# A change to a kernel

A Trainium2 kernel in raw Bass. Each change is traced through the code before it is run; then its result is given, and at the end why.

## The inputs

From the reference program:

~~~python
D_MODEL = 1024
BATCH = 1
SEQ = 1024
DEPTH = 1
DEC_BATCH = 1
DEC_SEQ = 64
PAST_LEN = 512
CHUNK = 64
D_MIX = D_MODEL
RW_WIDTH = D_MIX // 2
RW_HD = 64
RW_HEADS = RW_WIDTH // RW_HD
RW_W_RANK = 64
RW_A_RANK = 64
RW_G_RANK = 128
RW_COLS = 3 * RW_WIDTH + RW_W_RANK + RW_A_RANK + RW_G_RANK
RW_GN_EPS = 64e-5
DA_WIDTH = D_MIX - RW_WIDTH
DA_HEADS = 4
DA_HD = 64
DA_VD = 2 * DA_HD
DA_COLS = 3 * DA_WIDTH
DA_SCALE = 1.0 / math.sqrt(DA_HD)
ROT_DIM = DA_HD // 4
ROPE_THETA = 500000.0
Q_BLOCK = 128
IN_COLS = RW_COLS + DA_COLS
PEER_HEADS = 8
PEER_NKEYS = 128
PEER_N = PEER_NKEYS * PEER_NKEYS
PEER_DK = 256
PEER_HALF = PEER_DK // 2
PEER_TOPK = 16
PEER_BLOCK = 128
LN_EPS = 1e-5
ALPHA = (2.0 * DEPTH) ** 0.25
BETA = (8.0 * DEPTH) ** -0.25
kernel_name = 'hymba_rwkv7_diffattn_peer_stream_step'
~~~

The reference program's inputs, by name, type and shape:

~~~text
x_prompt: float32 [1, 1024, 1024]
x_sample: float32 [1, 64, 1024]
cache_k: float32 [1, 1, 512, 4, 128]
cache_v: float32 [1, 1, 512, 4, 128]
state_wkv: float32 [1, 1, 8, 64, 64]
state_shift: float32 [1, 1, 1, 1792]
ln_in_g: float32 [1024]
ln_in_b: float32 [1024]
w_in: float32 [1, 1024, 3328]
shift_mu: float32 [1, 1792]
rw_w0: float32 [1, 512]
rw_w2: float32 [1, 64, 512]
rw_a0: float32 [1, 512]
rw_a2: float32 [1, 64, 512]
rw_g2: float32 [1, 128, 512]
rw_kk: float32 [1, 512]
rw_ka: float32 [1, 512]
rw_rk: float32 [1, 8, 64]
rw_lnx_g: float32 [1, 512]
rw_lnx_b: float32 [1, 512]
da_lq1: float32 [1, 64]
da_lk1: float32 [1, 64]
da_lq2: float32 [1, 64]
da_lk2: float32 [1, 64]
da_subln_g: float32 [1, 128]
w_out: float32 [1, 1024, 1024]
ln1_g: float32 [1, 1024]
ln1_b: float32 [1, 1024]
peer_wq: float32 [1, 1024, 2048]
peer_subkeys: float32 [1, 8, 2, 128, 128]
peer_u: float32 [1, 16384, 1024]
peer_v: float32 [1, 16384, 1024]
ln2_g: float32 [1, 1024]
ln2_b: float32 [1, 1024]
~~~

## The kernel

This version passes the check below. Parts that the changes do not touch are left out, as marked.

~~~python
from contextlib import ExitStack
import math
import numpy as np
import concourse.bass as bass
from concourse import mybir
F32 = mybir.dt.float32
I32 = mybir.dt.int32
U32 = mybir.dt.uint32
ALU = mybir.AluOpType
ACT = mybir.ActivationFunctionType
AX = mybir.AxisListType
P = 128
D = 1024
KT = D // P
SEQ, DEC, PAST = 1024, 64, 512
CH = 64
HD = 64
RW = 512
NJ = RW // P
RW_COLS = 1792
DA = 512
ROT = 16
# ... lines 23 to 28 left out
PH, NK, TOPK = 8, 128, 16
SLOTS = PH * TOPK
SEG = 256
NCH = SEG // CH
NT = SEG // P
# ... lines 34 to 37 left out
QUAD = 32
EIGHTH = 8
MU, W0, A0, KKW, KAW, RKW, LXG, LXB, SHIFT, SUBG = 0, 14, 18, 22, 26, 30, 34, 38, 42, 56
NPAR = 57
ROW_A, ROW_B = 4, 12
NCAND = ROW_A * TOPK + ROW_B * 4
NBLOCK = P + HD + 2 * P + 2 * CH + CH + 6 * CH + SEG + TOPK + QUAD + NPAR + P
LOW = -3.0e38
class Segment:
    def __init__(self, n, sample, start, width):
        self.n, self.sample, self.start, self.width = n, sample, start, width
        self.rows = min(width, P)
        self.tiles = (width + P - 1) // P
        self.chunks = width // CH
        self.last = sample or start + width == SEQ
# ... lines 53 to 71 stand in the diff
def merged(s):
    out = stage("embed", 1, [("main", "embed", s, 0)])[0]
    for j in range(NJ):
        *r, a = stage("pair", 1, [("main", k, s, j) for k in ("rwkv", "levels", "chunks")] + [("attn", "attn", s, j)])
        r = [x for y in r for x in y]
        late = len(r) - 4
        places = [0, 1, 2, 3] + [3 + (late - 3) * (i + 1) // (len(a) - 4) for i in range(len(a) - 4)]
# ... lines 79 to 86 stand in the diff
    return SLOTS // folds(g)
# ... lines 88 to 90 left out
    return sum(u_pieces(x) for x in range(g))
# ... lines 92 to 97 left out
def pieces_before(g):
    return sum(v_pieces(x) for x in range(g))
def fills(g):
    return QUAD // EIGHTH
# ... lines 102 to 109 stand in the diff
        return [("raw", 5, 0.5), ("shifted", 1, 4), ("decay", 1, 3), ("grams", 1, 2)]
    if kind == "levels":
        return [("level", 1.2, 0.7)] * 5
    if kind == "chunks":
        return [("p1", 0.7, 0.6), ("u", 0.7, 0.6), ("state", 0.7, 0.6)] * s.chunks + [("mean", 1, 1), ("variance", 1, 1.5), ("end", 1, 2)]
    if kind == "attn":
        steps = [("qkv", 4, 0.5), ("rope", 1, 1.5)]
        for t in range(s.tiles):
            n = len(maps(s, t))
# ... lines 119 to 127 stand in the diff
    left_v = [(q, c) for q in range(v_pieces(g - 1)) for c in range(2)] if g > 0 else []
# ... lines 129 to 153 left out
def ring_homes():
    wide_from = pieces_before(len(TILES) - 2) + BESIDE
    times = [0, 0, u_before(len(TILES)) // 2, u_before(len(TILES)) // 2]
    last, homes = [None] * 4, []
    for n in range(pieces_before(len(TILES))):
        half = n % 2 if n < wide_from else (n - wide_from) % 4
        times[half] += 1
        homes.append((half, times[half], last[half]))
        last[half] = n
    return homes
# ... lines 164 to 175 stand in the diff
            at = end
    for g in range(SEGMENTS[-1].first_tile, len(TILES) + 1):
        order += alternate(g)
    return order
class Tally:
    def __init__(self, eng, own):
        self.eng, self.own, self.seen, self.made = eng, own, {}, 0
    def next(self, sem, n=1):
        self.seen[sem.name] = self.seen.get(sem.name, 0) + n
        self.eng.wait_ge(sem, self.seen[sem.name])
    def rounds(self, sem, n=1):
# ... lines 187 to 189 left out
    def link(self, ins):
        self.made += 1
        ins.then_inc(self.own, 1)
        self.eng.wait_ge(self.own, self.made)
# ... lines 194 to 196 left out
def build(nc, ins, outs):
# ... lines 198 to 200 left out
    with ctx:
# ... lines 202 to 215 left out
        ident = part(P)
# ... lines 217 to 225 left out
        par = part(NPAR)
# ... lines 227 to 235 left out
        lora_wa = sb("lora_wa", [P, RW])
        lora_g = sb("lora_g", [P, RW])
        rope = sb("rope", [P, len(TILES), ROT])
        ln2 = sb("ln2", [P, 2, D])
        hT = sb("hT", [P, KT, SEG])
        mixT = sb("mixT", [P, KT, SEG])
        wts = sb("wts", [P, 2, KT, 3 * P])
        wl_al = sb("wl_al", [P, SEG])
        gate_in = sb("gate_in", [P, SEG])
# ... lines 245 to 248 left out
        idx_t = sb("idx_t", [P, 2, NT, P], I32)
        ring_u = sb("ring_u", [P, ROWS, D])
        ring_v = sb("ring_v", [P, ROWS, D])
        h1 = sb("h1", [P, 4, D])
# ... lines 253 to 261 left out
        top = [0]
        def carve(*shape):
# ... lines 264 to 268 left out
                return a
# ... lines 270 to 285 stand in the diff
        delta = carve(SEG)
        lw = carve(SEG)
        cum = carve(SEG)
        cumx = carve(SEG)
        a_t = carve(SEG)
# ... lines 291 to 294 left out
        top[0] = 0
# ... lines 296 to 301 left out
        top[0] = early_end
        rkv = carve(3, SEG)
        g_t = carve(SEG)
# ... lines 305 to 332 left out
        top[0] = 2 * NCAND + SLOTS * TOPK
# ... lines 334 to 336 left out
        qsT = carve(2, SEG)
        shift_rows = carve(P)[0:14, :]
        assert top[0] <= 3000
        top[0] = 3000
        scores = carve(NT, 2 * PH, NK)
        v16 = carve(NT, 2 * PH, TOPK)
        i16f = carve(2 * PH, TOPK)
        work = carve(NK)
        t16 = carve(NT, PH, TOPK)
# ... lines 346 to 351 left out
        top[0] = 0
        cand = carve(2, NCAND)
        hot = carve(SLOTS, TOPK)
        top[0] = 8900
        i16 = carve(NT, 2 * PH, TOPK).bitcast(U32)
        pos = carve(NT, PH, TOPK).bitcast(U32)
        posb = carve(4, PH * TOPK).bitcast(U32)
        skT = carve(2 * PH, NK)
        idx_f = carve(NT, SLOTS)
        top[0] = 9600
        lam_work = carve(HD)
        lam_in = carve(4, HD)
        pm = ctx.enter_context(nc.psum_tensor("pm", [P, 6, 512], F32))
# ... lines 365 to 376 left out
        S = {n: sem(n) for n in names}
# ... lines 378 to 381 left out
        def enter(eng, me, kind, s, j):
            place = {"embed": 0, "rwkv": 1 + j, "attn": 1, "project": 1 + NJ}[kind]
            attn = NJ * s.n + {"embed": 0, "rwkv": 0, "attn": j, "project": NJ}[kind]
            for other in ("sp", "act", "pe", "dve"):
                if other != me:
                    eng.wait_ge(S["bar_" + other], PER_SEG_MAIN * s.n + place + 1)
                    if attn:
                        eng.wait_ge(S["abar_" + other], attn)
        def leave(eng, me, chain="main"):
# ... lines 391 to 397 left out
        def interleave(mixing, u_part, v_part, extra):
            for kind, g, arg in order:
# ... lines 400 to 403 left out
                elif kind == "v":
                    v_part(g, *arg)
# ... lines 406 to 416 stand in the diff
            return slice(c * CH, c * CH + CH)
        def halves():
            return (slice(0, HD), slice(HD, P))
# ... lines 420 to 425 stand in the diff
            return range(3 * j, min(3 * j + 3, 2 * PH))
# ... lines 427 to 430 left out
        SETS = []
        for s in SEGMENTS:
# ... lines 433 to 444 stand in the diff
        def _(sp):
            tl = Tally(sp, None)
            loaded = [0]
# ... lines 448 to 454 stand in the diff
            sp.sem_inc(S["bar_sp"], 1)
            sp_steps = []
            for s in SEGMENTS:
# ... lines 458 to 464 stand in the diff
                    if s.n > 0:
                        tl.next(S["keys_found"])
                        load_set(set_number("embed", s, 0) + 1)
                    for t in range(s.tiles):
                        sp.dma_start(x_in[0:s.rows, t, :], x_rows(s, t)).then_inc(S[f"x_in{t}"], 16)
                        if t == 0:
                            for i, name in enumerate(("ln_in_g", "ln_in_b")):
                                sp.dma_start(ln_mix[:, i, :], ins[name].partition_broadcast(P)).then_inc(S["lnm_in"], 16)
# ... lines 473 to 482 left out
                    sp.sem_inc(S["bar_sp"], 1)
# ... lines 484 to 488 left out
                        sp.sem_inc(S["bar_sp"], 1)
# ... lines 490 to 497 left out
                        sp.sem_inc(S["bar_sp"], 1)
                elif kind == "attn":
# ... lines 500 to 508 left out
                    for t in range(s.tiles):
                        tl.next(S["roped"])
                        r = slice(s.start + t * P, s.start + t * P + s.rows)
                        sp.dma_start(out_k[0, 0, r, j, :], qk[0:s.rows, t, P:2 * P]).then_inc(S["kv_stored"], 16)
                        sp.dma_start(out_v[0, 0, r, j, :], vals[0:s.rows, s.past // P + t, :]).then_inc(S["kv_stored"], 16)
                    tl.next(S["kv_stored"], 32 * s.tiles)
                    tl.next(S["qkT_read"], 2 * s.tiles)
                    if not s.sample:
                        sp.dma_start(kt_d[j, :, s.past:s.past + s.width], keysT[:, s.past:s.past + s.width]).then_inc(S["kt_stored"], 16)
# ... lines 518 to 528 stand in the diff
                    if s.sample:
# ... lines 530 to 547 stand in the diff
            pool.memset(spread_w[:, :, :, :, :].rearrange("p a b c d -> p (a b c d)"), 0.0)
# ... lines 549 to 598 left out
        def _(act):
# ... lines 600 to 624 left out
            def extra(kind, g):
# ... lines 626 to 631 left out
                elif kind == "close":
# ... lines 633 to 635 left out
                    if g > 0:
# ... lines 637 to 642 stand in the diff
                        enter(act, "act", kind, s, j)
                        for t in range(s.tiles):
                            tl.next(S["mv"])
                            act.activation(sd1[0:s.rows], mv1[0:s.rows, 1:2], ACT.Sqrt, bias=eps_ln[0:s.rows, :]).then_inc(S["sd"], 1)
                            for i in range(2):
                                tl.next(S["t_full"])
                                act.activation(hT[:, 4 * i:4 * i + 4, sl(s, t)],
# ... lines 650 to 655 stand in the diff
# ... lines 656 to 658 left out
                        act.activation(gate_in[:, 0:s.width], gate_in[:, 0:s.width], ACT.Sigmoid)
# ... lines 660 to 676 stand in the diff
# ... lines 677 to 728 left out
                    elif kind == "attn":
# ... lines 730 to 743 left out
                        for t in range(s.tiles):
# ... lines 745 to 769 left out
                            act.activation(rms[0:r], ss[0:r], ACT.Sqrt, bias=eps_ln[0:r, :], scale=1.0 / P).then_inc(S["rms_ready"], 1)
                            yield "probs"
                            tl.next(S["oT_full"])
                            act.activation(mixT[:, NJ + j, sl(s, t)], pm[:, 4, P:P + r], ACT.Copy, scale=sub_scale[:, :]).then_inc(S["oT_read"], 1)
                            yield "out"
# ... lines 775 to 784 stand in the diff
                                tl.next(S["t_full"])
                                act.activation(hT[:, 4 * i:4 * i + 4, sl(s, t)],
                                               pm[:, 4 + i, :].rearrange("p (k n) -> p k n", n=P)[:, :, 0:s.rows],
# ... lines 788 to 807 stand in the diff
                            tl.next(S["shift_full"])
                            act.activation(shift_rows, pm[0:14, 4, 0:P], ACT.Copy).then_inc(S["shift_read"], 1)
                    elif kind == "topk":
                        tl.next(S["max_exp"])
                        act.activation(t16[0:s.rows, j], t16[0:s.rows, j], ACT.Exp).then_inc(S["exp_ready"], 1)
# ... lines 813 to 823 stand in the diff
# ... lines 824 to 827 left out
        def _(pe):
# ... lines 829 to 831 left out
            pe.sem_inc(S["bar_pe"], 1)
            def dense(out, lhs, rhs, more=False):
# ... lines 834 to 842 stand in the diff
                                         ident[0:s.rows, 0:s.rows])
                    x.then_inc(S["t_full"], 1)
# ... lines 845 to 873 left out
            def extra(kind, g):
                if kind == "open" and g > 0:
# ... lines 876 to 881 left out
                    else:
# ... lines 883 to 888 stand in the diff
                        enter(pe, "pe", kind, s, j)
# ... lines 890 to 897 stand in the diff
                            dense(pm[:, 2 + x, 0:s.width], lambda k: column(k0, x)[:, k, :], lambda k: hT[:, k, 0:s.width]
                                  ).then_inc(S["lora_full"], 1)
                        leave(pe, "pe")
# ... lines 901 to 917 stand in the diff
# ... lines 918 to 969 left out
                    elif kind == "chunks":
# ... lines 971 to 996 left out
                        if s.last:
# ... lines 998 to 1008 stand in the diff
                        k0 = set_number("attn", s, j)
                        pe.wait_ge(S[f"w{k0 % 2}"], weights_in(k0))
                        for t in range(s.tiles):
                            dense(pm[0:s.rows, 3 + t, 0:3 * P], lambda k: hT[:, k, sl(s, t)],
                                  lambda k: wts[:, k0 % 2, k, :]).then_inc(S["qkv_full"], 1)
# ... lines 1014 to 1024 left out
                        for t in range(s.tiles):
# ... lines 1026 to 1054 left out
                            pe.transpose(pm[:, 4, P:P + r], o_s[0:r], ident[0:r, 0:r]).then_inc(S["oT_full"], 1)
                            yield "out"
                        tl.next(S["oT_read"])
# ... lines 1058 to 1121 stand in the diff
            interleave({c: mixing(STEPS[c]) for c in STEPS}, u_part, v_part, extra)
        @block.vector
        def _(v):
# ... lines 1125 to 1139 left out
            def layer_norm(x, stats, mv, sd, r, gain, said, dev, ready, src=None):
                src = x if src is None else src
# ... lines 1142 to 1149 left out
            def shift(dst, src, w, mu, kept, tmp):
                tl.link(v.tensor_copy(src[:, 0:1], kept))
# ... lines 1152 to 1157 stand in the diff
                    row, slot = n % HALVES * PIECE + k, q * PIECE + k
# ... lines 1159 to 1186 left out
            def mixing(steps):
                for kind, s, j in steps:
# ... lines 1189 to 1203 left out
                    elif kind == "rwkv":
# ... lines 1205 to 1208 left out
                        if s.n == 0 and j == 0:
                            v.wait_ge(S["late_in"], 16 * 7)
# ... lines 1211 to 1217 stand in the diff
                            if x == 1:
# ... lines 1219 to 1280 left out
                    elif kind == "attn":
# ... lines 1282 to 1319 left out
                            yield "out"
# ... lines 1321 to 1332 stand in the diff
                            layer_norm(h1[0:s.rows, g % 4, :], st3, mv3, sd3, s.rows, ln_mix, S["mv"], S["sd"], S["h_ready"],
# ... lines 1334 to 1367 stand in the diff
                        p_flat = pos[0:r, t].rearrange("p h k -> p (h k)")
# ... lines 1369 to 1401 left out
def top16(v, tl, x, work, values, places):
    tl.link(v.max(values[:, 0:8], x))
    tl.link(v.max_index(places[:, 0:8], values[:, 0:8], x))
    tl.link(v.match_replace(work, values[:, 0:8], x, LOW))
    tl.link(v.max(values[:, 8:16], work))
    tl.link(v.max_index(places[:, 8:16], values[:, 8:16], work))
# ... lines 1408 to 1412 left out
    half = ROT // 2
    pos = np.concatenate([np.arange(SEQ), PAST + np.arange(DEC)]).astype(np.float32)
    inv = np.power(np.float32(THETA), -np.arange(half, dtype=np.float32) * np.float32(2.0 / ROT)).astype(np.float32)
    ang = pos[:, None] * inv[None, :]
    both = np.concatenate([np.cos(ang), np.sin(ang)], 1).astype(np.float32)
# ... lines 1418 to 1422 left out
    sets = [w_in[:, 3 * RW:3 * RW + 2 * P]]
# ... lines 1424 to 1441 left out
    parts = [np.eye(P), r == t, same, same / HD] + causal + [first] + lower
# ... lines 1443 to 1452 left out
    arrays, ins = {}, {}
    for name in _INS:
        arrays[f"in_{name}"] = np.ascontiguousarray(inputs[name])
        ins[name] = nc.dram_tensor(f"in_{name}", arrays[f"in_{name}"].shape, F32, kind="ExternalInput").ap()
# ... lines 1457 to 1465 left out
        ins[name] = nc.dram_tensor(f"in_{name}", arrays[f"in_{name}"].shape, F32, kind="ExternalInput").ap()
# ... lines 1467 to 1470 left out
~~~

## The check

Each version is built for the chip and then run in the instruction-level simulator with its race detector on. The run must end, and the outputs must be finite and agree with the reference within bounds. A version can fail by a data race, a semaphore race, a deadlock, NaN or inf, wrong values, a read of memory that it has not written, or a refusal by the build. The simulator fills memory that was never written with NaN and refuses most reads of bytes that still belong to an earlier tile. The race detector takes semaphore waits and drains, with what follows from them, as order. Queue order serves between TensorE's matmuls and transposes, except in the row-tile case below; on another engine it does not order a compute instruction's write after an earlier compute instruction's read, whatever the distance. It also counts as data races, when nothing orders them, two engines on one PSUM bank and 32-partition quadrant, reads included; two matmuls from different row tiles of one tiling mode into one bank and quadrant; and two Pool instructions in which different Q7 cores both read or both write the same 16 partitions, the cores being counted from each operand's start partition. A wait on an engine's compute instruction covers its earlier compute instructions. Most reads of SBUF or PSUM bytes last written under another tensor's name are refused, padding included.

## Change 1, to the kernel above

~~~diff
--- before.py
+++ after.py
@@ -53,19 +53,25 @@
         self.past = PAST if sample else start
         self.first_tile = n * NT
         self.pos = (SEQ if sample else start)
+        self.passes = [[t] for t in range(self.tiles)] if n == 0 else [list(range(self.tiles))]
 SEGMENTS = [Segment(i, False, i * SEG, SEG) for i in range(SEQ // SEG)] + [Segment(SEQ // SEG, True, 0, DEC)]
 TILES = [(s, t) for s in SEGMENTS for t in range(s.tiles)]
 def main_steps(s):
     steps = [("embed", s, 0)]
     for j in range(NJ):
         steps += [("rwkv", s, j), ("levels", s, j), ("chunks", s, j)]
-    steps += [("project", s, 0), ("query", s, 0)]
-    steps += [("topk", s, t) for t in range(s.tiles)]
-    return steps
+    return steps + [x for part in closing(s) for x in part]
+def closing(s):
+    if len(s.passes) == 1:
+        return [("project", s, 0), ("norm", s, 0), ("query", s, 0)] + [("topk", s, t) for t in range(s.tiles)], []
+    return ([("project", s, 0), ("norm", s, 0), ("query", s, 0), ("project", s, 1), ("topk", s, 0)],
+            [("norm", s, 1), ("query", s, 1), ("topk", s, 1)])
+def pass_number(s, i):
+    return sum(len(x.passes) for x in SEGMENTS[:s.n]) + i
 def maps(s, t):
     return [(0, 1)] if s.past + t * P + s.rows <= 512 else [(0,), (1,)]
 def stage(name, n, parts):
-    out = [[((chain, x[0]), x[1], x[2]) for x in cuts(kind, s)] for chain, kind, s, j in parts]
+    out = [[((chain, x[0]), x[1], x[2]) for x in cuts(kind, s, j)] for chain, kind, s, j in parts]
     all_u, all_v = (sum(x[i] for y in out for x in y) for i in (1, 2))
     u, v = BUDGET[name]
     return [[(x[0], x[1] / all_u * u / n, x[2] / all_v * v / n) for x in y] for y in out]
@@ -79,8 +85,19 @@
         for i, x in enumerate(r):
             out.append(x)
             out += [y for y, at in zip(a, places) if at == i]
-    out += stage("project", 1, [("main", "project", s, 0)])[0] + stage("query", 1, [("main", "query", s, 0)])[0]
-    return out + [x for t in range(s.tiles) for x in stage("topk", s.tiles, [("main", "topk", s, t)])[0]]
+    return out + closed(s, 0)
+def closed(s, part):
+    out = []
+    for kind, _, j in closing(s)[part]:
+        n = s.tiles if kind == "topk" else len(s.passes)
+        if kind == "project" and len(s.passes) == 1:
+            both = stage("project", 1, [("main", "project", s, j), ("main", "norm", s, j)])
+            out += both[0] + both[1]
+        elif kind in ("query", "topk"):
+            out += stage(kind, n, [("main", kind, s, j)])[0]
+        elif len(s.passes) > 1:
+            out += stage("project", n * 3, [("main", kind, s, j)])[0]
+    return out
 def folds(g):
     return P // TILES[g][0].rows
 def u_slots(g):
@@ -102,8 +119,9 @@
 def block_pieces(g):
     return v_pieces(g) // fills(g)
 STEPS = {"main": [x for s in SEGMENTS for x in main_steps(s)], "attn": [("attn", s, j) for s in SEGMENTS for j in range(NJ)]}
+FIRST_ROUND = 0.42
 BUDGET = {"embed": (0.065, 0.09), "pair": (0.67 / NJ, 0.54 / NJ), "project": (0.135, 0.055), "query": (0.085, 0.13), "topk": (0.045, 0.185)}
-def cuts(kind, s):
+def cuts(kind, s, j):
     if kind == "embed":
         return [("tile", 1, 2)] * s.tiles + [("lora", 4, 0.5), ("end", 0.5, 2)]
     if kind == "rwkv":
@@ -119,9 +137,11 @@
             steps += [("scores", 1 / n, 0.5 / n), ("max", 0.7 / n, 1 / n)] * n + [("probs", 1.5, 0.5), ("out", 1, 0.7)]
         return steps + [("end", 0.5, 0.5)]
     if kind == "project":
-        return [("set", 1, 0.7)] * KT + [("tile", 0.5, 2)] * s.tiles
+        return [("set", 1, 0.7)] * KT
+    if kind == "norm":
+        return [("tile", 0.5, 2)] * len(s.passes[j])
     if kind == "query":
-        return [("query", 1, 1)] * (2 * PH) + [("keys", 0.5, 2)] * s.tiles
+        return [("query", 1, 1)] * (2 * PH) + [("keys", 0.5, 1)]
     return [("ranks", 1, 1), ("first", 1, 2), ("second", 1, 2)]
 def spread(g, mixes):
     left_u = [(q, part) for q in range(u_pieces(g)) for part in range(2)] if g < len(TILES) else []
@@ -164,12 +184,12 @@
 def plan():
     order = [("mix", None, x[0]) for x in merged(SEGMENTS[0])]
     for s in SEGMENTS[:-1]:
-        mixes = merged(SEGMENTS[s.n + 1])
+        mixes = closed(s, 1) + merged(SEGMENTS[s.n + 1])
         rounds = range(s.first_tile, s.first_tile + s.tiles)
         share, at, half = [x[1] / sum(y[1] for y in mixes) + x[2] / sum(y[2] for y in mixes) for x in mixes], 0, 0.0
         for g in rounds:
             end = at
-            while end < len(mixes) and (g == rounds[-1] or half < 2.0 * (g - rounds[0] + 1) / s.tiles):
+            while end < len(mixes) and (g == rounds[-1] or half < 2.0 * (FIRST_ROUND if g == 0 else (g - rounds[0] + 1) / s.tiles)):
                 half += share[end]
                 end += 1
             order += spread(g, mixes[at:end])
@@ -270,16 +290,16 @@
             names = "abcd"[:len(shape)]
             kw = {c: v for c, v in zip(names[1:], shape[1:])}
             return a.rearrange(f"p ({' '.join(names)}) -> p {' '.join(names)}", **kw)
-        top[0] = 3000
+        top[0] = 3000 + NT * D
         ln_mix = carve(2, D)
         top[0] = 0
         st1 = carve(2, 6)
         mv1 = carve(2)
         sd1 = carve(1)
+        top[0] = 4200
         raw2 = carve(2, SEG + 1)
         dif = carve(SEG)
-        assert top[0] <= 3000
-        top[0] = 3000 + 2 * D
+        top[0] = 3000
         x_in = carve(NT, D)
         top[0] = 0
         raw = carve(3, SEG + 1)
@@ -406,11 +426,15 @@
                 else:
                     extra(kind, g)
             assert all(next(x, None) is None for x in mixing.values())
+        def head_bank(t, c):
+            return 2 + t + 2 * (c // 2 % 2)
         def score_map(s, t, c):
             nk = s.past + t * P + s.rows
             if len(maps(s, t)) == 1:
                 return pm[0:s.rows, 3 + c, 0:nk]
             return pm[0:s.rows, 3:5, :].rearrange("p a n -> p (a n)")[:, 0:nk]
+        def columns(s, i):
+            return slice(s.passes[i][0] * P, s.passes[i][-1] * P + s.rows)
         def sl(s, t):
             return slice(t * P, t * P + s.rows)
         def cols(s, c):
@@ -420,6 +444,7 @@
         def x_rows(s, t):
             src = ins["x_sample"] if s.sample else ins["x_prompt"]
             return src[0, s.start + t * P:s.start + t * P + s.rows, :]
+        RAW = ((1, 0), (2, 2), (0, 1))
         def column(k, x):
             return wts[:, k % 2, :, x * P:(x + 1) * P]
         def queries(j):
@@ -433,12 +458,10 @@
             SETS.append(("embed", 0))
             for j in range(NJ):
                 SETS += [("rwkv", j), ("attn", j)]
-            SETS += [("out", i) for i in range(3)] + [("q", i) for i in range(6)]
-        PER_SEG = 2 * NJ + 1 + 9
-        def set_number(kind, s, j):
-            base = s.n * PER_SEG
-            return base + {"embed": 0, "rwkv": 1 + 2 * j, "attn": 2 + 2 * j, "out": 2 * NJ + 1 + j,
-                           "q": 2 * NJ + 4 + j}[kind]
+            SETS += ([("out", i) for i in range(3)] + [("q", i) for i in range(6)]) * len(s.passes)
+        HOME = {x: i for i, x in enumerate(SETS[:2 * NJ + 1 + 9])}
+        def set_number(kind, s, j, i=0):
+            return s.n * (2 * NJ + 1) + 9 * pass_number(s, i if kind in ("out", "q") else 0) + HOME[kind, j]
         def weights_in(k):
             return 16 * (k // 2 + 1)
         @block.sync
@@ -448,7 +471,7 @@
             def load_set(k):
                 if k < len(SETS):
                     n = set_width(*SETS[k])
-                    src = ins["sets"][k % PER_SEG, :, 0:KT * n].rearrange("p (k n) -> p k n", n=n)
+                    src = ins["sets"][HOME[SETS[k]], :, 0:KT * n].rearrange("p (k n) -> p k n", n=n)
                     sp.dma_start(wts[:, k % 2, :, 0:n], src).then_inc(S[f"w{k % 2}"], 16)
             sp.dma_start(block_in[:, :], ins["block"]).then_inc(S["const_in"], 16)
             sp.dma_start(lam_in[:, :, :], ins["lams"].rearrange("p (a b) -> p a b", b=HD)).then_inc(S["const_in"], 16)
@@ -458,7 +481,8 @@
                 sp_steps.append(("embed", s, 0))
                 for j in range(NJ):
                     sp_steps += [("rwkv", s, j), ("attn", s, j), ("chunks", s, j)]
-                sp_steps += [("project", s, 0), ("query", s, 0)]
+                for i in range(len(s.passes)):
+                    sp_steps += [("project", s, i), ("query", s, i)]
             for kind, s, j in sp_steps:
                 out_k, out_v = (k_s, v_s) if s.sample else (k_p, v_p)
                 if kind == "embed":
@@ -518,11 +542,12 @@
                         tl.next(S["kt_stored"], 16)
                     sp.sem_inc(S["abar_sp"], 1)
                 elif kind == "project":
-                    enter(sp, "sp", kind, s, j)
-                    for i, name in enumerate(("ln1_g", "ln1_b")):
-                        sp.dma_start(ln_mix[:, i, :], ins[name][0].partition_broadcast(P)).then_inc(S["lnm_in"], 16)
-                    sp.dma_start(skT[:, :, :], ins["subkeys"].rearrange("p (c n) -> p c n", n=NK)).then_inc(S["sk_in"], 16)
-                    base = set_number("out", s, 0)
+                    if j == 0:
+                        enter(sp, "sp", kind, s, j)
+                        for i, name in enumerate(("ln1_g", "ln1_b")):
+                            sp.dma_start(ln_mix[:, i, :], ins[name][0].partition_broadcast(P)).then_inc(S["lnm_in"], 16)
+                        sp.dma_start(skT[:, :, :], ins["subkeys"].rearrange("p (c n) -> p c n", n=NK)).then_inc(S["sk_in"], 16)
+                    base = set_number("out", s, 0, j)
                     for i in range(3):
                         tl.next(S["wset"])
                         load_set(base + i + 2)
@@ -530,18 +555,19 @@
                         sp.wait_ge(S["h_ready"], 2 * len(TILES))
                         sp.dma_start(h1[s.rows:2 * s.rows, s.first_tile % 4, :], h1[0:s.rows, s.first_tile % 4, :]).then_inc(S["h1_twin"], 16)
                 elif kind == "query":
-                    base = set_number("q", s, 0)
+                    base = set_number("q", s, 0, j)
                     for i in range(6):
                         n = len(queries(i))
                         tl.next(S["q_full"], n)
-                        if i >= 0 and i < 5:
+                        if i < 5 or j + 1 < len(s.passes):
                             load_set(base + i + 2)
                     if s.last:
                         dst = sh_s if s.sample else sh_p
                         tl.next(S["shift_read"])
                         sp.dma_start(dst[0, 0, 0].rearrange("(c p) -> c p", p=P), shift_rows).then_inc(S["shift_stored"], 16)
                         tl.next(S["shift_stored"], 16)
-                    sp.sem_inc(S["bar_sp"], 1)
+                    if j + 1 == len(s.passes):
+                        sp.sem_inc(S["bar_sp"], 1)
         @block.gpsimd
         def _(pool):
             tl = Tally(pool, S["own_pool"])
@@ -637,6 +663,11 @@
                         rows = TILES[g - 1][0].rows
                         tl.next(S["mv2s"])
                         act.activation(sd2[0:rows, :], mv2[0:rows, 1:2], ACT.Sqrt, bias=eps_ln[0:rows, :]).then_inc(S["sd2s"], 1)
+            def turned(s, t):
+                act.wait_ge(S["idx_turned"], s.first_tile + t + 1)
+                if s.n >= 2:
+                    act.wait_ge(S["v_summed"], pieces_before(SEGMENTS[s.n - 1].first_tile))
+                act.activation(idx_t[:, s.n % 2, t, 0:s.rows], pm[:, 5, t * P:t * P + s.rows], ACT.Copy).then_inc(S["idx_t_ready"], 1)
             def mixing(steps):
                 for kind, s, j in steps:
                     if kind == "embed":
@@ -650,6 +681,9 @@
                                                pm[:, i, :].rearrange("p (k n) -> p k n", n=P)[:, :, 0:s.rows],
                                                ACT.Copy).then_inc(S["t_read"], 1)
                             yield "tile"
+                        if s.n > 0:
+                            for t in range(SEGMENTS[s.n - 1].tiles):
+                                turned(SEGMENTS[s.n - 1], t)
                         for x in range(2):
                             tl.next(S["lora_full"])
                             act.activation(raw2[:, x, 1:1 + s.width], pm[:, 2 + x, 0:s.width], ACT.Copy).then_inc(S["lora_read"], 1)
@@ -660,17 +694,17 @@
                         leave(act, "act")
                         yield "end"
                     elif kind == "rwkv":
+                        w = s.width
+                        for x, bank in RAW:
+                            tl.next(S["raw_full"])
+                            act.activation(raw[:, x, 1:1 + w], pm[:, bank, 0:w], ACT.Copy).then_inc(S["raw_read"], 1)
                         enter(act, "act", kind, s, j)
-                        w = s.width
-                        for x in (1, 0, 2):
-                            tl.next(S["raw_full"])
-                            act.activation(raw[:, x, 1:1 + w], pm[:, x, 0:w], ACT.Copy).then_inc(S["raw_read"], 1)
                         tl.next(S["lo_full"])
-                        act.activation(lw[:, 0:w], pm[:, 1, 0:w], ACT.Sigmoid, bias=par[:, W0 + j:W0 + j + 1]).then_inc(S["lo_sig"], 1)
+                        act.activation(lw[:, 0:w], pm[:, 0, 0:w], ACT.Sigmoid, bias=par[:, W0 + j:W0 + j + 1]).then_inc(S["lo_sig"], 1)
                         tl.next(S["lo_full"])
-                        act.activation(a_t[:, 0:w], pm[:, 0, 0:w], ACT.Sigmoid, bias=par[:, A0 + j:A0 + j + 1]).then_inc(S["lo_sig"], 1)
+                        act.activation(a_t[:, 0:w], pm[:, 2, 0:w], ACT.Sigmoid, bias=par[:, A0 + j:A0 + j + 1]).then_inc(S["lo_sig"], 1)
                         tl.next(S["lo_full"])
-                        act.activation(g_t[:, 0:w], pm[:, 2, 0:w], ACT.Copy).then_inc(S["lo_sig"], 1)
+                        act.activation(g_t[:, 0:w], pm[:, 1, 0:w], ACT.Copy).then_inc(S["lo_sig"], 1)
                         yield "raw"
                         yield "shifted"
                         tl.next(S["cum_ready"])
@@ -775,10 +809,12 @@
                         leave(act, "act", "attn")
                         yield "end"
                     elif kind == "project":
-                        enter(act, "act", kind, s, j)
+                        if j == 0:
+                            enter(act, "act", kind, s, j)
                         for n in range(KT):
                             yield "set"
-                        for t in range(s.tiles):
+                    elif kind == "norm":
+                        for t in s.passes[j]:
                             tl.next(S["mv"])
                             act.activation(sd3[0:s.rows], mv3[0:s.rows, 1:2], ACT.Sqrt, bias=eps_ln[0:s.rows, :]).then_inc(S["sd"], 1)
                             for i in range(2):
@@ -788,20 +824,20 @@
                                                ACT.Copy).then_inc(S["t_read"], 1)
                             yield "tile"
                     elif kind == "query":
+                        n, own = pass_number(s, j) * 2 * PH, columns(s, j)
                         for c in range(2 * PH):
                             tl.next(S["q_full"])
                             if c >= 2:
-                                act.wait_ge(S["qs_full"], s.n * 2 * PH + c - 1)
-                            act.activation(qsT[:, c % 2, 0:s.width], pm[:, c % 2, 0:s.width], ACT.Copy).then_inc(S["q_read"], 1)
-                            if c % 4 == 3:
-                                act.wait_ge(S["qs_full"], s.n * 2 * PH + c + 1)
-                                for t in range(s.tiles):
-                                    x = act.activation(scores[0:s.rows, t, c - 3:c + 1, :],
-                                                       pm[0:s.rows, 2 + t, :].rearrange("p (c n) -> p c n", n=NK), ACT.Copy)
+                                act.wait_ge(S["qs_full"], n + c - 1)
+                            act.activation(qsT[:, c % 2, own], pm[:, c % 2, own], ACT.Copy).then_inc(S["q_read"], 1)
+                            if c % 2 == 1:
+                                act.wait_ge(S["qs_full"], n + c + 1)
+                                for t in s.passes[j]:
+                                    x = act.activation(scores[0:s.rows, t, c - 1:c + 1, :],
+                                                       pm[0:s.rows, head_bank(t, c), 0:2 * NK].rearrange("p (c n) -> p c n", n=NK), ACT.Copy)
                                 x.then_inc(S["qs_read"], 1)
                             yield "query"
-                        for t in range(s.tiles):
-                            yield "keys"
+                        yield "keys"
                         if s.last:
                             if s.sample:
                                 act.wait_ge(S["shift_stored"], 16)
@@ -813,11 +849,8 @@
                         yield "ranks"
                         yield "first"
                         g = s.first_tile + j
-                        act.wait_ge(S["idx_turned"], g + 1)
-                        if s.n >= 2:
-                            act.wait_ge(S["v_summed"], pieces_before(SEGMENTS[s.n - 1].first_tile))
-                        act.activation(idx_t[:, s.n % 2, j, 0:s.rows], pm[:, 5, 0:s.rows], ACT.Copy).then_inc(S["idx_t_ready"], 1)
                         if s.sample:
+                            turned(s, j)
                             act.activation(idx[:, s.n % 2, j, 0:u_slots(g)], pm[:, 4, 0:u_slots(g)], ACT.Copy)
                             act.activation(gates[:, s.n % 2, j, 0:u_slots(g)], pm[:, 4, P:P + u_slots(g)], ACT.Copy).then_inc(S["folded"], 1)
                         yield "second"
@@ -834,9 +867,9 @@
                 for k in range(KT):
                     x = pe.matmul(out, lhs(k), rhs(k), start=(k == 0), stop=(k == KT - 1 and not more))
                 return x
-            def transpose_tile(s, t, src, bank):
+            def transpose_tile(s, t, src, bank, later):
                 for i in range(2):
-                    if t > 0:
+                    if later:
                         tl.next(S["t_read"])
                     for k in range(4):
                         x = pe.transpose(pm[:, bank + i, k * P:k * P + s.rows], src[0:s.rows, (4 * i + k) * P:(4 * i + k + 1) * P],
@@ -883,6 +916,10 @@
                         for h in halves():
                             x = pe.matmul(pacc[h, 0, 0:rows], wgt[h, 0:u_slots(g - 1)], ident[h, h], start=True, stop=True, skip_group_check=True)
                     x.then_inc(S["weight_turned"], 1)
+            def raw_row(s, j, x, bank):
+                k = set_number("rwkv", s, j)
+                pe.wait_ge(S[f"w{k % 2}"], weights_in(k))
+                dense(pm[:, bank, 0:s.width], lambda n: column(k, x)[:, n, :], lambda n: hT[:, n, 0:s.width]).then_inc(S["raw_full"], 1)
             def mixing(steps):
                 for kind, s, j in steps:
                     if kind == "embed":
@@ -890,8 +927,14 @@
                         k0 = set_number("embed", s, 0)
                         for t in range(s.tiles):
                             tl.next(S["h_ready"])
-                            transpose_tile(s, t, x_in[:, t, :], 0)
+                            transpose_tile(s, t, x_in[:, t, :], 0, t > 0)
                             yield "tile"
+                        if s.n > 0:
+                            old = SEGMENTS[s.n - 1]
+                            for t in range(old.tiles):
+                                pe.wait_ge(S["idx_ready"], old.first_tile + t + 1)
+                                pe.transpose(pm[:, 5, t * P:t * P + old.rows], idx_f[0:old.rows, t, :], ident[0:old.rows, 0:old.rows]
+                                             ).then_inc(S["idx_turned"], 1)
                         tl.next(S["t_read"], 2)
                         pe.wait_ge(S[f"w{k0 % 2}"], weights_in(k0))
                         for x in range(2):
@@ -901,17 +944,17 @@
                         yield "lora"
                         yield "end"
                     elif kind == "rwkv":
+                        w = s.width
+                        if j == 0:
+                            if s.n == 0:
+                                pe.wait_ge(S["late_in"], 16 * 7)
+                            tl.next(S["lora_read"], 2)
+                            for x, bank in RAW:
+                                raw_row(s, j, x, bank)
                         enter(pe, "pe", kind, s, j)
-                        w = s.width
-                        k0 = set_number("rwkv", s, j)
-                        if s.n == 0 and j == 0:
-                            pe.wait_ge(S["late_in"], 16 * 7)
-                        pe.wait_ge(S[f"w{k0 % 2}"], weights_in(k0))
-                        for x in (1, 0, 2):
-                            dense(pm[:, x, 0:w], lambda k: column(k0, x)[:, k, :], lambda k: hT[:, k, 0:w]).then_inc(S["raw_full"], 1)
                         c = slice(j * P, (j + 1) * P)
-                        for bank, m, x in ((1, lora_wa[0:64, c], wl_al[0:64, 0:w]), (0, lora_wa[64:128, c], wl_al[64:128, 0:w]),
-                                           (2, lora_g[:, c], gate_in[:, 0:w])):
+                        for bank, m, x in ((0, lora_wa[0:64, c], wl_al[0:64, 0:w]), (2, lora_wa[64:128, c], wl_al[64:128, 0:w]),
+                                           (1, lora_g[:, c], gate_in[:, 0:w])):
                             tl.next(S["raw_read"])
                             pe.matmul(pm[:, bank, 0:w], m, x, start=True, stop=True).then_inc(S["lo_full"], 1)
                         yield "raw"
@@ -998,11 +1041,23 @@
                             for h in halves():
                                 x = pe.matmul(pm[h, 0, 0:HD], st[h], ident[h, h], start=True, stop=True)
                             x.then_inc(S["out_full"], 1)
+                        elif j + 1 < NJ:
+                            raw_row(s, j + 1, *RAW[0])
                         yield "mean"
                         tl.next(S["ysq_ready"])
                         pe.matmul(pm[:, 1, 0:w], mean2[:, :], sq[:, 0:w], start=True, stop=True).then_inc(S["var_full"], 1)
                         leave(pe, "pe")
+                        if not s.last and j + 1 < NJ:
+                            raw_row(s, j + 1, *RAW[1])
                         yield "variance"
+                        if s.last:
+                            tl.next(S["out_read"])
+                            if j + 1 < NJ:
+                                raw_row(s, j + 1, *RAW[0])
+                                raw_row(s, j + 1, *RAW[1])
+                        tl.next(S["ysd"])
+                        if j + 1 < NJ:
+                            raw_row(s, j + 1, *RAW[2])
                         yield "end"
                     elif kind == "attn":
                         enter(pe, "pe", kind, s, j)
@@ -1058,64 +1113,65 @@
                         leave(pe, "pe", "attn")
                         yield "end"
                     elif kind == "project":
-                        enter(pe, "pe", kind, s, j)
+                        if j == 0:
+                            enter(pe, "pe", kind, s, j)
                         for i in range(3):
-                            k0 = set_number("out", s, i)
+                            k0 = set_number("out", s, i, j)
                             pe.wait_ge(S[f"w{k0 % 2}"], weights_in(k0))
                             for n in range(3 * i, min(3 * i + 3, KT)):
-                                for t in range(s.tiles):
+                                for t in s.passes[j]:
                                     out = pm[0:s.rows, 2 * t + n // 4, (n % 4) * P:(n % 4 + 1) * P]
                                     dense(out, lambda k: mixT[:, k, sl(s, t)], lambda k: column(k0, n % 3)[:, k, :], True)
                                     x = pe.matmul(out, hT[:, n, sl(s, t)], scaled[:, :], start=False, stop=True)
                                 if n == min(3 * i + 2, KT - 1):
                                     x.then_inc(S["wset"], 1)
                                 yield "set"
-                        for t in range(s.tiles):
+                    elif kind == "norm":
+                        for t in s.passes[j]:
                             tl.next(S["h_ready"])
-                            transpose_tile(s, t, h1[:, (s.first_tile + t) % 4, :], 4)
+                            transpose_tile(s, t, h1[:, (s.first_tile + t) % 4, :], 4, t > s.passes[j][0])
                             yield "tile"
                         tl.next(S["t_read"], 2)
                     elif kind == "query":
                         def query(c):
-                            k0 = set_number("q", s, c // 3)
+                            k0 = set_number("q", s, c // 3, j)
                             if c % 3 == 0:
                                 pe.wait_ge(S[f"w{k0 % 2}"], weights_in(k0))
-                            dense(pm[:, c % 2, 0:s.width], lambda k: column(k0, c % 3)[:, k, :], lambda k: hT[:, k, 0:s.width]
-                                  ).then_inc(S["q_full"], 1)
+                            dense(pm[:, c % 2, own], lambda k: column(k0, c % 3)[:, k, :], lambda k: hT[:, k, own]).then_inc(S["q_full"], 1)
+                        own = columns(s, j)
                         query(0)
                         for c in range(2 * PH):
                             if c + 1 < 2 * PH:
                                 query(c + 1)
                             tl.next(S["q_read"])
-                            if c % 4 == 0:
-                                tl.next(*((S["qs_read"], 1) if c > 0 else (S["sk_in"], 16)))
-                            for t in range(s.tiles):
-                                x = pe.matmul(pm[0:s.rows, 2 + t, (c % 4) * NK:(c % 4 + 1) * NK], qsT[:, c % 2, sl(s, t)], skT[:, c, :],
+                            if c == 0 and j == 0:
+                                tl.next(S["sk_in"], 16)
+                            if c % 2 == 0 and c >= 4:
+                                tl.next(S["qs_read"])
+                            for t in s.passes[j]:
+                                x = pe.matmul(pm[0:s.rows, head_bank(t, c), (c % 2) * NK:(c % 2 + 1) * NK], qsT[:, c % 2, sl(s, t)], skT[:, c, :],
                                               start=True, stop=True, skip_group_check=True)
                             x.then_inc(S["qs_full"], 1)
                             yield "query"
-                        for t in range(s.tiles):
-                            yield "keys"
-                        tl.next(S["qs_read"])
+                        yield "keys"
+                        tl.next(S["qs_read"], 2)
                         if s.last:
                             pe.transpose(pm[0:14, 4, 0:P], prev[:, 1 if s.sample else 0, :], ident[:, :]).then_inc(S["shift_full"], 1)
                     elif kind == "topk":
-                        for cut in cuts(kind, s)[:-1]:
+                        for cut in cuts(kind, s, j)[:-1]:
                             yield cut[0]
                         g = s.first_tile + j
-                        pe.wait_ge(S["idx_ready"], g + 1)
-                        if j > 0:
-                            pe.wait_ge(S["idx_t_ready"], g)
-                        x = pe.transpose(pm[:, 5, 0:s.rows], idx_f[0:s.rows, j, :], ident[0:s.rows, 0:s.rows])
                         if s.sample:
                             n = u_slots(g)
+                            pe.wait_ge(S["idx_ready"], g + 1)
+                            pe.transpose(pm[:, 5, 0:s.rows], idx_f[0:s.rows, j, :], ident[0:s.rows, 0:s.rows])
                             for f, h in enumerate(halves()):
                                 pe.matmul(pm[h, 4, 0:n], ident[0:s.rows, 0:s.rows], idx_f[0:s.rows, j, f * n:(f + 1) * n], start=True, stop=True,
                                           skip_group_check=True)
                             for f, h in enumerate(halves()):
                                 x = pe.matmul(pm[h, 4, P:P + n], ident[0:s.rows, 0:s.rows], gates[0:s.rows, s.n % 2, j, f * n:(f + 1) * n],
                                               start=True, stop=True, skip_group_check=True)
-                        x.then_inc(S["idx_turned"], 1)
+                            x.then_inc(S["idx_turned"], 1)
                         yield "second"
                         if j == s.tiles - 1:
                             leave(pe, "pe")
@@ -1152,6 +1208,18 @@
                 tl.link(v.tensor_tensor(tmp[:, 0:w], src[:, 0:w], src[:, 1:w + 1], ALU.subtract))
                 tl.link(v.scalar_tensor_tensor(dst, tmp[:, 0:w], mu, src[:, 1:w + 1], ALU.mult, ALU.add))
                 tl.link(v.tensor_copy(kept, src[:, w:w + 1]))
+            def best(s, t, h):
+                r, c = s.rows, 2 * h
+                for x in range(c, c + 2):
+                    top16(v, tl, scores[0:r, t, x, :], work[0:r, :], v16[0:r, t, x, :], i16[0:r, t, x, :])
+                s1, s2 = v16[0:r, t, c, :], v16[0:r, t, c + 1, :]
+                left = cand[0:r, 0, 0:ROW_A * TOPK].rearrange("p (a b) -> p a b", a=ROW_A)
+                rest = cand[0:r, 0, ROW_A * TOPK:NCAND].rearrange("p (a b) -> p a b", a=ROW_B)
+                tl.link(v.tensor_tensor(left, s1[:, 0:ROW_A, None].to_broadcast([r, ROW_A, TOPK]),
+                                        s2[:, None, :].to_broadcast([r, ROW_A, TOPK]), ALU.add))
+                tl.link(v.tensor_tensor(rest, s1[:, ROW_A:TOPK, None].to_broadcast([r, ROW_B, 4]),
+                                        s2[:, None, 0:4].to_broadcast([r, ROW_B, 4]), ALU.add))
+                top16(v, tl, cand[0:r, 0, :], work[0:r, 0:NCAND], t16[0:r, t, h, :], pos[0:r, t, h, :])
             def u_part(g, q, part):
                 n = u_before(g) + q
                 for k in range(part * PIECE // 2, (part + 1) * PIECE // 2):
@@ -1211,7 +1279,7 @@
                         def chunked(x):
                             return x.rearrange("p (c t) -> p c t", t=CH)
                         yield "raw"
-                        for x in (1, 0, 2):
+                        for x, bank in RAW:
                             tl.next(S["raw_read"])
                             c = 4 * x + j
                             shift(rkv[:, x, 0:w], raw[:, x, :], w, par[:, MU + c:MU + c + 1], prev[:, which, c:c + 1], delta)
@@ -1321,12 +1389,15 @@
                         leave(v, "dve", "attn")
                         yield "end"
                     elif kind == "project":
-                        enter(v, "dve", kind, s, j)
+                        if j == 0:
+                            enter(v, "dve", kind, s, j)
                         for n in range(KT):
                             yield "set"
-                        tl.next(S["lnm_in"], 32)
+                    elif kind == "norm":
+                        if j == 0:
+                            tl.next(S["lnm_in"], 32)
                         tl.next(S["wset"], 3)
-                        for t in range(s.tiles):
+                        for t in s.passes[j]:
                             g = s.first_tile + t
                             if g >= 4:
                                 v.wait_ge(S["y_stored"], 16 * (g - 3))
@@ -1334,34 +1405,23 @@
                                        pm[0:s.rows, 2 * t:2 * t + 2, :].rearrange("p a n -> p (a n)"))
                             yield "tile"
                     elif kind == "query":
-                        r = s.rows
-                        def best(t, c):
-                            for x in range(c, c + 4):
-                                top16(v, tl, scores[0:r, t, x, :], work[0:r, :], v16[0:r, t, x, :], i16[0:r, t, x, :])
-                            one = v16[0:r, t, c:c + 4].rearrange("p (h c) k -> p h c k", c=2)
-                            s1, s2 = one[:, :, 0, :], one[:, :, 1, :]
-                            left = cand[0:r, :, 0:ROW_A * TOPK].rearrange("p h (a b) -> p h a b", a=ROW_A)
-                            rest = cand[0:r, :, ROW_A * TOPK:NCAND].rearrange("p h (a b) -> p h a b", a=ROW_B)
-                            tl.link(v.tensor_tensor(left, s1[:, :, 0:ROW_A, None].to_broadcast([r, 2, ROW_A, TOPK]),
-                                                    s2[:, :, None, :].to_broadcast([r, 2, ROW_A, TOPK]), ALU.add))
-                            tl.link(v.tensor_tensor(rest, s1[:, :, ROW_A:TOPK, None].to_broadcast([r, 2, ROW_B, 4]),
-                                                    s2[:, :, None, 0:4].to_broadcast([r, 2, ROW_B, 4]), ALU.add))
-                            for h in range(2):
-                                top16(v, tl, cand[0:r, h, :], work[0:r, 0:NCAND], t16[0:r, t, c // 2 + h, :], pos[0:r, t, c // 2 + h, :])
                         for c in range(2 * PH):
-                            if c % 4 == 0 and c > 0:
+                            if c % 2 == 0 and c > 0:
                                 tl.next(S["qs_read"])
-                            if c >= 4 and c % 2 == 0 and c % 4 // 2 < s.tiles:
-                                best(c % 4 // 2, c - 4 - c % 4)
+                                best(s, s.passes[j][0], c // 2 - 1)
+                            elif c > 1 and len(s.passes[j]) > 1:
+                                best(s, s.passes[j][1], c // 2 - 1)
                             yield "query"
                         tl.next(S["qs_read"])
-                        for t in range(s.tiles):
-                            best(t, 2 * PH - 4)
-                            if t == s.tiles - 1:
-                                v.sem_inc(S["keys_found"], 1)
-                            yield "keys"
+                        best(s, s.passes[j][0], PH - 1)
+                        if s.passes[j] == [s.tiles - 1]:
+                            v.sem_inc(S["keys_found"], 1)
+                        yield "keys"
                     elif kind == "topk":
                         r, t = s.rows, j
+                        if t > 0 and len(s.passes) == 1:
+                            best(s, t, PH - 1)
+                            v.sem_inc(S["keys_found"], 1)
                         tl.link(v.tensor_copy(i16f[0:r], i16[0:r, t]))
                         tl.link(v.tensor_copy(hmax[0:r], t16[0:r, t, :, 0]))
                         tl.told(v.tensor_tensor(t16[0:r, t], t16[0:r, t], hmax[0:r, :, None].to_broadcast([r, PH, TOPK]), ALU.subtract), S["max_exp"])
~~~

### Trace

1. Hunk order, facts only.
- `passes`: segment 0 gets [[0],[1]], every other segment one pass. `closing`, `closed`, `cuts`, `FIRST_ROUND` and `plan` reorder the steps.
- Carves: `ln_mix` moves to 3000 + NT*D, `x_in` to 3000, `raw2` and `dif` to 4200.
- `head_bank`, `columns`, `RAW`, `HOME` and `set_number` re-index PSUM banks and weight sets.
- SP: project and query run per pass; load_set follows `HOME`.
- ACT: `turned` moves the idx_t copy from topk into the next segment's embed. Raw copies precede `enter`. Scores are copied two heads at a time.
- PE: the idx transposes move into embed, `raw_row` is prefetched in chunks, query uses `head_bank`, and the topk transpose stays only for the sample.
- DVE: `best` works one head at a time, with keys_found moved.

2. Do the yields agree with the cuts? Project yields KT times and norm once per tile of the pass. Query yields 16 times "query" and once "keys", and topk yields ranks, first, second. PE, ACT and DVE all match in the printed lines. The assert on exhausted generators therefore has no printed reason to fire.

3. Weight sets: a segment has 9 sets before its closing and 9 per pass. `set_number` gives s.n*9 + 9*pass_number + HOME. For segment 0, out in pass 1 starts at 9 + 9 = 18, and SETS holds 9 embed/rwkv/attn entries, then 9, then 9. Segment 1 embed is 9 + 18 = 27, the length of segment 0's part. Query pass 0 loads base+2 to base+7 (i = 5 allowed because j+1 < 2), so its last two loads are pass 1's out sets 0 and 1. In the last pass i = 5 is skipped, and embed loads set+1 after keys_found. The numbers agree.

4. Carves: scores occupies 3000 to 7096, tile 0 in 3000..5048 and tile 1 in 5048..7096. `x_in` is 3000..5048 and `ln_mix` 5048..7096. Does pass 0 of segment 0 destroy ln_mix before norm 1 reads it? Pass 0 writes tile 0 only, so ln_mix stays. In pass 1 the tile 1 scores are written after norm. `x_in` is reloaded only after `tl.next(S["keys_found"])`. For [[0],[1]] the increment comes in pass 1, as `s.passes[j] == [s.tiles - 1]`. For [[0,1]] it comes in topk 1, and for the sample in query. That is one per segment.

5. qs_read: ACT increments at c = 1, 3, ..., 15, eight times per pass. PE takes one at c = 4, 6, ..., 14 (six) and two at the end, eight. DVE takes seven in the loop and one after, eight. The first refill of a bank is at c = 4 (bank 2+t), waiting for the first read, which emptied that bank. At c = 6 bank 4+t waits for the second. Closed.

6. Project pass 1 writes banks 2 and 3 after PE has waited for all eight qs_read. Norm 1 transposes into banks 4 and 5, whose score reads in pass 0 (bank 4) are also covered. `later` is false for t = 1 there, and the two t_read of norm 0 were taken by the trailing `tl.next(S["t_read"], 2)`.

7. Moved idx transposes. PE in embed, for s.n = 1, old = segment 0 with two tiles:
`pe.wait_ge(S["idx_ready"], old.first_tile + t + 1)`, then
`pe.transpose(pm[:, 5, t * P:t * P + old.rows], ...).then_inc(S["idx_turned"], 1)`.
Trip t = 0: idx_ready >= 1, write bank 5 columns 0..127, idx_turned = 1. Trip t = 1: idx_ready >= 2, write bank 5 columns 128..255, idx_turned = 2.
ACT in `turned`: t = 0 does `act.wait_ge(S["idx_turned"], s.first_tile + t + 1)`, that is >= 1, then reads `pm[:, 5, 0:128]`.

8. What holds the second transpose back until that read is done, or the read back until the second transpose is done? The ACT wait is met by 1, from the first transpose alone. The PE's only wait before the second is idx_ready >= 2, which comes from DVE. The removed lines were `if j > 0: pe.wait_ge(S["idx_t_ready"], g)`, which made tile 1's transpose follow tile 0's copy; the new loop has none. Both touch bank 5 on all four quadrants with disjoint columns.

9. Could an indirect order exist? DVE's idx_ready for tile 1 comes from topk 1, earlier than embed, and does not depend on ACT's new copy of tile 0. PE's later `tl.next(S["t_read"], 2)` follows both transposes and counts the embed copies that ACT made before `turned`. Nothing printed joins the two. The Trainium skill's page on PSUM says disjoint columns of one bank and quadrant still collide between TensorE writes and ScalarE reads, and that the hardware does not arbitrate. The check counts this as a data race. The same pair recurs at segments 2, 3 and the sample's embed.

10. Does idx_t arrive in time for its users? V pieces of tile 0 belong to round 1; round 0 takes mixes until half reaches 0.84. The closed part is about 0.25 of two and embed about 0.155, so embed falls in round 0. The v_summed wait refers to tiles two segments back, already summed. No cycle appears.

11. Prefetched `raw_row`: bank 0 in "mean", bank 2 after "mean", bank 1 after `tl.next(S["ysd"])`. ACT writes raw (0..771) before `enter`; which carves the previous chunks still read there is in left-out lines, as are the increments of out_read and ysd. No verdict is taken from them. `raw2` at 4200..4970 lies over x_in tile 1, and ACT writes it after lora_full, which follows the transposes of x_in on PE.

12. Weighing: the bookkeeping of passes, sets and scores closes. The bank 5 pair in steps 7 to 9 stands on every schedule, since no printed wait orders tile 1's transpose against ACT's read of tile 0. It is first met in segment 1's embed, before any value could go wrong. The forecast is a data race by PSUM bank conflict; a hang through the unseen prefetch waits is a lesser possibility.

Verdict before the run: it fails with a data race (chance of passing: 7 in 100).

### Result

The version failed with a data race.

~~~text
PsumBankConflict: PSUM bank conflict (core 0): Activation READ(pm) and the earlier PE WRITE(pm) both use PSUM bank 5, partitions 0-31, and nothing orders them: the earlier instruction is PE instruction #1750 and engine Activation is only synchronized with PE instructions through #1749.
Prior Instruction I-13455 :  PE Matmult wait:S[idx_ready]>=2 out=[dt.float32@pm_set+2688:[[3072, 128], [1, 128]]] in=[dt.float32@block_in_set:[[1513, 128], [1, 128]], dt.float32@arena_set+12356:[[12560, 128], [1, 128]]] start_tensor_calc=True stop_tensor_calc=True is_transpose=True tile_size=(128, 128) tile_position=(0, 0)  update:S[idx_turned]++1
Current Instruction I-8658 : ACT Activation wait:S[idx_turned]>=1 out=[dt.int32@idx_t_set:[[512, 128], [1, 128]]] in=[dt.float32@pm_set+2560:[[3072, 128], [1, 128]], 0, 1, 0] func=ActivationFunctionType.Copy  update:S[idx_t_ready]++1
~~~

## Trying a fix

Steps 7 to 9 found this. PE #1750 is tile 1's transpose, while ACT's wait `S[idx_turned]>=1` covers only tile 0's, #1749. The repair makes `turned` wait for all the segment's transposes; the later segments use the same line.

~~~diff
--- before.py
+++ after.py
@@ -665,5 +665,5 @@
                         act.activation(sd2[0:rows, :], mv2[0:rows, 1:2], ACT.Sqrt, bias=eps_ln[0:rows, :]).then_inc(S["sd2s"], 1)
             def turned(s, t):
-                act.wait_ge(S["idx_turned"], s.first_tile + t + 1)
+                act.wait_ge(S["idx_turned"], s.first_tile + s.tiles)
                 if s.n >= 2:
                     act.wait_ge(S["v_summed"], pieces_before(SEGMENTS[s.n - 1].first_tile))
~~~

Segment 0 now needs idx_turned 2, segment 1 needs 4, and the sample still needs 9. PE issues both transposes without waiting for either copy, so no cycle arises, and bank 5 is read only after the last write. The remaining risk lies in the prefetched `raw_row` and the early writes of `raw`, whose neighbours are partly left out and which this fault may have hidden. Chance of passing: 74 in 100.

The patched version passed the check.

The run confirms that one changed line in `turned` closes the bank 5 conflict and that no second fault stood behind it in the simulator; the patched version was not run on a chip. The patch cures the fault: both transposes come before the first copy. It gives up starting tile 0's copy before tile 1's transpose. A PE wait on `idx_t_ready` before tile 1's transpose was the other place. The sample's threshold is unchanged.

## Why change 1 failed

The rule that decides is the check's: two engines on one PSUM bank and quadrant must be ordered, whatever columns they touch. Before the change, tile 1's transpose waited for tile 0's copy, through `idx_t_ready` in topk; the new loop batches the transposes and kept a wait that counts by tile.

The Trainium skill's PSUM page measured a TensorE write against a ScalarE read at disjoint columns of one bank and quadrant as `PSUM_COLLISION` with wrong data, so a run on a chip can go wrong whenever the two overlap (not run).

The trace in hindsight. Steps 7 to 9 decided it.

Step 1 is false in "Scores are copied two heads at a time": ACT now copies `c - 1:c + 1`, two of the 2 * PH score columns, which `best` takes as one head (`c = 2 * h`); the earlier kernel copied four columns, two heads.

Step 10 is false in "about 0.25 of two and embed about 0.155": `plan` divides by the sums over all mixes (about 1.09 and 1.17), giving about 0.22 and 0.14. Embed still falls in round 0.

Step 11 is false in "`raw2` at 4200..4970": `raw2` is 2*257 = 514 long and ends at 4714; `dif` ends at 4970. Its order of the prefetch holds only where `s.last` is false; in the last segments banks 0 and 2 are both filled after "variance", behind `tl.next(S["out_read"])`.

Steps 9 and 10 rest partly on left-out lines, for where idx_ready is raised and that the older pieces are "already summed". Step 11's doubts about out_read, ysd and raw are not settled by the failure; the patched version, which keeps those lines, passed the simulator check.

To carry over. When one engine writes a PSUM bank and quadrant that another engine reads, check every such pair, whatever columns the two touch: either the read waits for the write, or the write waits for the read. Where writes are batched ahead of their readers, look for a dropped wait that used to separate them, and for a reader's wait that counts only the write to its own columns.
